# A change to a kernel

A Trainium2 kernel in raw Bass. Each change is traced through the code before it is run; then its result is given, and at the end why.

## The inputs

From the reference program:

~~~python
D_MODEL = 1024
BATCH = 1
SEQ = 512
DEPTH = 1
HEAD_DIM = 64
N_HEADS_NSA = 8
N_KV_NSA = 2
GROUP_NSA = N_HEADS_NSA // N_KV_NSA
N_HEADS_FOX = 8
MIX_WIDTH = (N_HEADS_NSA + N_HEADS_FOX) * HEAD_DIM
NSA_Q_W = N_HEADS_NSA * HEAD_DIM
NSA_KV_W = N_KV_NSA * HEAD_DIM
FOX_W = N_HEADS_FOX * HEAD_DIM
PROJ_SIZES = (NSA_Q_W, NSA_KV_W, NSA_KV_W, NSA_KV_W, NSA_KV_W, NSA_KV_W, NSA_KV_W,
              3 * N_HEADS_NSA, FOX_W, FOX_W, FOX_W, N_HEADS_FOX)
IN_WIDTH = sum(PROJ_SIZES)
D_FF = 2816
D_PLE = 256
ROPE_THETA = 500000.0
ROT_DIM = HEAD_DIM // 4
CMP_BLOCK = 32
CMP_STRIDE = 16
CMP_HIDDEN = 256
SEL_BLOCK = 64
SEL_TOPK = 16
WINDOW = 512
NSA_Q_BLOCK = 32
FOX_Q_BLOCK = 128
FORCED_SCORE = 1e6
EPS = 1e-6
NEG = -1e30
N_META = 16
HGRN_HEADS = 8
HGRN_EXPAND = 128
HGRN_FDIM = HGRN_HEADS * HGRN_EXPAND
HGRN_VDIM = D_MODEL
HGRN_HEAD_V = HGRN_VDIM // HGRN_HEADS
CONV_DIM = D_MODEL
CONV_WIDTH = 3
FFN_CONV_WIDTH = 3
CHUNK = 64
IN_TOTAL = sum(IN_SIZES)
def setup_inputs(seed=0):
    out = dict(first_inputs(seed))
    for name, value in second_inputs(seed + 1).items():
        if name != "x":
            out[name + "_2"] = value
    return out
def setup_inputs(seed=0):
    import zlib
    import numpy as np
    out = dict(_drawn_inputs(seed))
    spreads = {}
    factors = {'q_norm_nsa': 2.757,
     'k_norm_cmp': 3.819,
     'k_norm_slc': 5.796,
     'k_norm_win': 6.628,
     'cmp_pos_k': 8.0,
     'cmp_pos_v': 3.469,
     'ffn2_norm': 3.491,
     'ple_gate_norm': 6.872,
     'ple_norm': 2.844,
     'lb_param_2': 8.0,
     'attn_norm_w_2': 4.246,
     'hgrn_norm_w_2': 61.747,
     'ffn_norm_w_2': 26.692,
     'ffn_conv_b_2': 40.075,
     'final_norm_w_2': 7.79}
    for name, (base, spread) in spreads.items():
        noise = np.random.default_rng([zlib.crc32(name.encode()), seed]).standard_normal(out[name].shape)
        drawn = base * np.exp(spread * noise) if base else spread * noise
        out[name] = jnp.asarray(drawn.astype(out[name].dtype))
    for name, factor in factors.items():
        out[name] = (out[name] * factor).astype(out[name].dtype)
    return out
~~~

## The kernel

This version passes the check below. Parts that the changes do not touch are left out, as marked.

~~~python
from contextlib import ExitStack
import concourse.bass as bass
from concourse import mybir
F32 = mybir.dt.float32
F32R = mybir.dt.float32r
BF16 = mybir.dt.bfloat16
U8 = mybir.dt.uint8
ACT = mybir.ActivationFunctionType
ALU = mybir.AluOpType
AX_X = mybir.AxisListType.X
P = 128
D = 1024
KD = D // P
S = 512
M = 16
# ... lines 16 to 21 left out
NKV = 2
DP = 256
CB, CS = 32, 16
NC = (S - CB) // CS + 1
CH = 256
# ... lines 27 to 32 left out
VH = 8
HG = VH // 2
# ... lines 35 to 68 left out
        at = 0
# ... lines 70 to 86 left out
NSA_KEYS = [(b, t, g) for g in range(NKV) for b, t in enumerate((U_KS, U_KW))]
# ... lines 88 to 98 left out
def level_sequence():
    seq, b = [], 0
    for lv in range(-1, LEVELS):
        for n in range(VH):
            seq.append((lv, n, b % 7))
            b += 1
        if 1 << max(lv, 0) < M:
            seq.append((lv, META, 7))
    return seq
def meta_updates(lv):
    return 1 if lv < 0 else 0 if 1 << lv >= M else 3 if 2 << lv < M else 1
def level_updates():
    n, out = 0, {}
    for lv in range(-1, LEVELS):
        if lv >= 0:
            n += meta_updates(lv - 1)
            out[lv - 1, META] = n
        for g in range(2):
            n += 1
            out[lv, g] = n
# ... lines 119 to 125 stand in the diff
LEVEL_SEQ = level_sequence()
LEVEL_UP = level_updates()
FIRST_CP = 5
# ... lines 129 to 135 stand in the diff
    with ctx:
        place = {"end": 0}
        def area(nbytes):
            at = place["end"]
            place["end"] = at + (nbytes + 31) // 32 * 32
            return at
        base = (nc.sbuf_base + 31) // 32 * 32
        ctx.enter_context(nc.sbuf_tensor("slab", [P, SLAB // 4], F32))
        def at(name, shape, off, dt=F32):
            return nc.alloc_sbuf_tensor_at(name, shape, dt, offset=base + off)
        def sb(name, shape, dt=F32):
            n = 1 if dt == U8 else 2 if dt == BF16 else 4
            for x in shape[1:]:
                n *= x
            return at(name, shape, area(n), dt)
        h = sb("h", [P, KD, T])
        XN = area(2 * KD * T * 4)
        xh = at("xh", [P, KD, T], XN, F32R)
        xl = at("xl", [P, KD, T], XN + KD * T * 4, F32R)
        raw = sb("raw", [P, 2, UNIT])
        whi = sb("whi", [P, 2, UNIT], F32R)
        WLO = area(2 * UNIT * 4)
        wlo = at("wlo", [P, 2, UNIT], WLO, F32R)
        TMP = area(4 * T * 4)
        tmp = at("tmp", [P, 4, T], TMP)
        ident = sb("ident", [P, P])
        ident_b = sb("ident_b", [P, P], BF16)
        causal = sb("causal", [P, P], BF16)
        headones = sb("headones", [P, P])
        rot = sb("rot", [P, P])
        COS = area(2 * S * 4)
        cosb = at("cosb", [P, S], COS)
        sinb = at("sinb", [P, S], COS + S * 4)
        cmpneg = sb("cmpneg", [P, TT, 32], BF16)
        cmprow = sb("cmprow", [P, TT])
        levelmask = sb("levelmask", [P, 8, P], U8)
        cols = sb("cols", [P, 3, P])
        ones1 = sb("ones1", [P, 1])
        epsc = sb("epsc", [P, 1])
        warm = sb("warm", [P, 4])
        negones = sb("negones", [FL0 + NH, P])
        headsel = sb("headsel", [FL0 + NH, NH])
        forget_b = sb("forget_b", [FL0 + NH, 1])
        rbs = sb("rbs", [P, T])
        std = sb("std", [P, 112])
        rstd = sb("rstd", [P, 112])
        lb = sb("lb", [P, 2, 8])
        lbt = sb("lbt", [P, 4, 8])
        ttm = sb("ttm", [P, 2, VH, 8])
        AR = area(2 * FT * S * 4)
        act_h = at("act_h", [P, FT, S], AR, F32R)
        act_l = at("act_l", [P, FT, S], AR + FT * S * 4, F32R)
        x_tok = at("x_tok", [P, TT, D], AR)
        meta_tok = at("meta_tok", [M, D], AR + 16384)
        rows_t = at("rows_t", [P, 3, P], AR + 20480)
        levels_f = at("levels_f", [P, 8, P], AR + 22528)
        causal_f = at("causal_f", [P, P], AR + 26624)
        cmpneg_f = at("cmpneg_f", [P, TT, 32], AR + 27136)
# ... lines 194 to 205 stand in the diff
        kcr = at("kcr", [P, 64], R2 + 42496)
        vcmp = at("vcmp", [P, NKV, TT, HD], AR + U_KS * S * 4)
        cstat = sb("cstat", [P, 4, 2 * TT])
        gsig = at("gsig", [P, TT, 24], R2 + 43264)
        w2 = at("w2", [P, 2, 2, HD], R2 + 43776)
        stat = at("stat", [P, 4, 12], R2 + 44800)
        otok = at("otok", [P, TT, D], XN + 4096)
        qs = at("qs", [P, 2, S], AR + U_KC * S * 4, F32R)
        FOX_SLOT = (W_OUT1 + 1) % 2
        kfox = whi[:, FOX_SLOT, :].rearrange("p (e x s) -> p e x s", e=2, x=2)
        qfox = wlo[:, FOX_SLOT, 0:2 * S].rearrange("p (e s) -> p e s", e=2)
        negsel = at("negsel", [P, 4, P], AR + U_VW * S * 4, F32R)
        csplit = at("csplit", [P, S], AR + U_VS * S * 4, F32R)
        cum = at("cum", [NH, S], R2 + 38912)
        osq = at("osq", [P, S], XN + 28672)
        kch = at("kch", [P, 2, 64], R2 + 40960, F32R)
        flg = [at("flg_ln", [NH, S], R2 + 30720), at("flg_log", [NH, S], R2 + 36864), at("flg_in", [NH, S], R2 + 28672)]
        gateT1 = at("gateT1", [FL0 + NH, S], R2 + 40960)
# ... lines 224 to 226 left out
        plxl = at("plxl", [P, KD, T], AR + 45056 + KD * T * 4, F32R)
        out2h = at("out2h", [P, KD, T], AR + 16896, F32R)
        out2l = at("out2l", [P, KD, T], AR, F32R)
        rbsq = at("rbsq", [P, T], COS)
        gateT = at("gateT", [P, KD, S], AR)
        eT = at("eT", [P, KD, T], XN + KD * T * 4)
        p_tok = at("p_tok", [P, TT, DP], COS)
        p_h = at("p_h", [P, 2, S], COS, F32R)
        p_l = at("p_l", [P, 2, S], XN, F32R)
        Q = at("Q", [P, VH, T], AR)
        Fg = at("Fg", [P, VH, T], AR + 16896)
        V = at("V", [P, TT + 1, D], AR + 33792)
        GA = at("GA", [P, KD, T], AR + 54272)
# ... lines 240 to 246 stand in the diff
        Tev = at("Tev", [P, 4224], AR + 16896)
        Tod = at("Tod", [P, 4 * T], TMP)
        decays = at("decays", [P, UNIT], WLO + W_OUT2 % 2 * UNIT * 4)
        hgain = at("hgain", [P, KD, S], XN)
        y_tok = at("y_tok", [P, TT, D], AR + 4096)
        assert place["end"] <= SLAB, place["end"]
        ps = ctx.enter_context(nc.psum_tensor("ps", [P, 8, 512], F32))
        def sem(name):
            return ctx.enter_context(nc.semaphore(name))
        const_in = sem("const_in")
        ident_in = sem("ident_in")
        masks_in = sem("masks_in")
        gains_in = sem("gains_in")
# ... lines 260 to 309 left out
        urstd = sem("urstd")
        unorm = sem("unorm")
        urot = sem("urot")
        rope_step = sem("rope_step")
        k_hi = sem("k_hi")
        k_lo = sem("k_lo")
        q_hi = sem("q_hi")
        q_lo = sem("q_lo")
        fox_k_hi = sem("fox_k_hi")
        fox_k_lo = sem("fox_k_lo")
        fox_q_hi = sem("fox_q_hi")
        fox_q_lo = sem("fox_q_lo")
        vtr = sem("vtr")
        vf_ready = sem("vf_ready")
# ... lines 324 to 329 stand in the diff
        cmp_sq = sem("cmp_sq")
        cmp_step = sem("cmp_step")
        g_ready = sem("g_ready")
        gate_mm = sem("gate_mm")
        fl_step = sem("fl_step")
        fl_v = sem("fl_v")
        c_staged = sem("c_staged")
        score_done = sem("score_done")
        nmax_done = sem("nmax_done")
        cmax_done = sem("cmax_done")
        csum_done = sem("csum_done")
        vcmp_zero = sem("vcmp_zero")
        vcmp_ready = sem("vcmp_ready")
        exp_done = sem("exp_done")
# ... lines 344 to 398 left out
        def w_view(buf, slot, kt):
            return buf[:, slot, :].rearrange("p (k n) -> p k n", k=kt)
# ... lines 401 to 407 left out
        def made_decays(lv):
            n = S >> lv
            c = VH * (S // 2 - 2 * n)
            flat = Tod[:, 0:VH * n] if lv == 1 else decays[:, c:c + VH * n]
            return flat.rearrange("p (n b) -> p n b", n=VH)
# ... lines 413 to 435 left out
        def _(sp):
            def const(dst, src):
                sp.dma_start(dst, src).then_inc(const_in, 16)
# ... lines 439 to 450 left out
                r = 0
                for name, n in ROWS[t]:
                    sp.dma_start(rows_t[r:r + n, t, :], row_source(name)).then_inc(rows_in, 16)
                    r += n
            for name in HEAD_ROWS:
                for half in range(2):
                    sp.dma_start(rows_t[r:r + 1, 2, half * HD:(half + 1) * HD], a[name]).then_inc(rows_in, 16)
                r += 1
            for dst, src in ((levels_f, "k_levels"), (causal_f, "k_causal"), (cmpneg_f, "k_cmpneg")):
                sp.dma_start(dst[:], a[src]).then_inc(masks_in, 16)
            def constants_in():
                const(headones[:], a["k_headones"])
                const(rot[:], a["k_rot"])
                const(cosb[:], a["k_cos"])
# ... lines 465 to 470 stand in the diff
                sp.dma_start(w_view(raw, slot, kt), src).then_inc(raw_in[slot], 16)
            def col_unit(name):
                w = a[name][0].rearrange("(k p) n -> p k n", p=P)
                return lambda c: w[:, :, bass.ds(c, UC)]
            def up(first, wa, wb):
                wa, wb = col_unit(wa), col_unit(wb) if isinstance(wb, str) else wb
                s = first % 2
                if first == 0:
                    load(2, s, KD, wa(UC))
                    constants_in()
                    load(3, 1 - s, KD, wb(UC))
                with sp.Fori(2 if first == 0 else 0, F // UC) as i:
                    load(first + 2 * i, s, KD, wa(i * UC))
                    load(first + 2 * i + 1, 1 - s, KD, wb(i * UC))
# ... lines 485 to 501 left out
            def cmp_weights(n, half):
                w1_in = a[("cmp_k_w1", "cmp_v_w1")[n]][0].rearrange("(k p) n -> p k n", p=P)
                sp.dma_start(w1[:, n, 8 * half:8 * half + 8], w1_in[:, 8 * half:8 * half + 8]).then_inc(cmp_in[n], 16)
# ... lines 505 to 549 left out
        def _(pool):
# ... lines 551 to 553 left out
            def lo(u, slot, n=UNIT):
                pool.wait_ge(hi_ready, u + 1)
                for c in range(0, n, LO_PIECE):
                    d = slice(c, c + LO_PIECE)
# ... lines 558 to 566 left out
            for c in range(UNIT // LO_PIECE):
                d = slice(c * LO_PIECE, (c + 1) * LO_PIECE)
# ... lines 569 to 588 left out
            def q_lo_of(n, q, u, ready, done):
                e = n % 2
                d, other = slice(e * HD, (e + 1) * HD), slice((1 - e) * HD, (2 - e) * HD)
# ... lines 592 to 636 left out
        def _(act):
            def hi(u, slot, landed, used=None, n=UNIT):
# ... lines 639 to 641 left out
                nc.scalar.activation(whi[:, slot, 0:n], raw[:, slot, 0:n], ACT.Copy).then_inc(hi_ready, 1)
# ... lines 643 to 656 left out
            def rounded(w, n, dst, gain, c0):
                act.wait_ge(h_ready, KD * w + n + 1)
                nc.scalar.activation(dst[:, n, c0:T], h[:, n, c0:T], ACT.Copy, scale=col(gain, n)).then_inc(xh_ready, 1)
# ... lines 660 to 662 left out
            def ffn_up(g, first, conv=False, ahead=0, last=True):
                def step(i, ahead):
# ... lines 665 to 673 left out
                    for j in range(2):
                        act.wait_ge(prod_done, FT * g + 2 * i + j + 1)
                        nc.scalar.activation(act_h[:, bass.ds(2 * i + j, 1), :],
                                             tmp[:, 2 + j:3 + j, 0:S], ACT.Copy).then_inc(acth_done, 1)
# ... lines 678 to 708 left out
            nc.scalar.activation(cols[:, 0, 0:KD], ps[:, 1, 0:KD], ACT.Copy).then_inc(cols_ready, 1)
            act.wait_ge(cols_ready, 1)
            def hi_first_two():
                act.wait_ge(raw_in[1], 16)
                nc.scalar.activation(whi[:, 1, :], raw[:, 1, :], ACT.Copy).then_inc(hi_ready, 2)
            def first_hi():
                act.wait_ge(raw_in[0], 16)
                for c in range(UNIT // LO_PIECE):
                    d = slice(c * LO_PIECE, (c + 1) * LO_PIECE)
                    piece = nc.scalar.activation(whi[:, 0, d], raw[:, 0, d], ACT.Copy)
                    piece.then_inc(hi_piece, 1)
            for n in range(KD):
                act.wait_ge(h_ready, n + 1)
                nc.scalar.activation(xh[:, n, M:T], ps[:, X_BANK[n], :], ACT.Copy, scale=col("ffn1_norm", n)).then_inc(xh_ready, 1)
# ... lines 723 to 733 left out
            for t in range(3):
                r = KD if t == 0 else 0
                nc.scalar.activation(cols[:, t, r:NROWS[t]], ps[:, 4, t * P + r:t * P + NROWS[t]], ACT.Copy).then_inc(cols_ready, 1)
            nc.scalar.activation(h[:, :, 0:M], ps[:, 4, 384:384 + KD * M].rearrange("p (n m) -> p n m", n=KD), ACT.Copy).then_inc(meta_ready, 1)
# ... lines 738 to 749 left out
                t = NORMED[n]
                act.wait_ge(u_ready, taken(t))
                if n:
                    act.wait_ge(ussq, n)
                nc.scalar.activation(tmp[:, 0, 0:S], uT[:, t, :], ACT.Square).then_inc(usq, 1)
            def head_std(n):
                act.wait_ge(ussq, n + 1)
                if n:
                    act.wait_ge(unorm, n)
                nc.scalar.activation(tmp[:, 1, 0:S], ps[:, SUM_BANK, :], ACT.Sqrt, bias=epsc[:, 0:1], scale=1.0 / HD).then_inc(ustd, 1)
            def windows(t, kind):
                for par in range(2):
                    for g in range(NKV):
# ... lines 763 to 768 stand in the diff
                        if of == g:
                            nc.scalar.activation(ksel[e * HD:(e + 1) * HD, g, b, 0, :], uT[g * HD:(g + 1) * HD, t, :], ACT.Copy).then_inc(k_hi, 1)
            def values(n):
                act.wait_ge(vtr, n + 1)
                nc.scalar.activation(vtok[:, :, n * P:(n + 1) * P], ps[:, turn_bank(n), :].rearrange("p (i d) -> p i d", i=TT),
                                     ACT.Copy).then_inc(v_ready, 1)
            def fox_values(b):
                act.wait_ge(tiles_done, tile0(W_IN1) + 12 + 8 + b + 1)
                for i in range(2 * (b % 2), 2 * (b % 2) + 2):
                    nc.scalar.activation(vtok[:, i, 2 * P + b // 2 * UC:2 * P + (b // 2 + 1) * UC], ps[:, b, i % 2 * UC:(i % 2 + 1) * UC],
                                         ACT.Copy, scale=rstd[:, 1 + i:2 + i]).then_inc(vf_ready, 1)
            def stage_q(n):
                d = slice(n % 2 * HD, (n % 2 + 1) * HD)
                nc.scalar.activation(qs[d, n % 2, :], uT[d, U_QA + n // 2, :], ACT.Copy).then_inc(q_hi, 1)
            def stage_fox_q(n):
                d = slice(n % 2 * HD, (n % 2 + 1) * HD)
                nc.scalar.activation(qfox[d, n % 2, :], uT[d, U_QF + n // 2, :], ACT.Copy).then_inc(fox_q_hi, 1)
# ... lines 786 to 790 left out
            head_std(1)
            head_square_of(2)
            act.wait_ge(u_ready, taken(U_VC))
            windows(U_VC, 1)
            head_std(2)
            head_square_of(3)
            hi_one(GATE_UNIT, KD * P)
            head_std(3)
            head_square_of(4)
            head_std(4)
            head_square_of(5)
            act.wait_ge(rope_step, 3)
            windows(U_KC, 0)
            hi_one(W_IN1 + 6)
# ... lines 805 to 810 stand in the diff
            head_std(7)
            head_square_of(8)
# ... lines 813 to 820 stand in the diff
            for c in range(3):
                nc.scalar.activation(gsig[:, :, GATE_OF[c]:24:3], ps[:, SMALL_BANK, 0:TT * 24].rearrange("p (i n) -> p i n", i=TT)[:, :, c:24:3],
                                     ACT.Sigmoid).then_inc(g_ready, 1)
            act.wait_ge(fl_v, 2)
            nc.scalar.activation(flg[1][:], flg[0][:], ACT.Exp).then_inc(fl_step, 1)
# ... lines 826 to 831 stand in the diff
                    nc.scalar.activation(hid[:, 1 - n, mt, :, 0:NC], ps[:, SMALL_BANK, c0:c0 + NKV * NC].rearrange("p (g n) -> p g n", g=NKV),
                                         ACT.Silu).then_inc(hid_ready, 1)
            hi_one(W_IN1 + 10)
            head_square_of(10)
            keys_hi(1)
            head_std(10)
            head_square_of(11)
            act.wait_ge(cmp_mm, 2)
            nc.scalar.activation(kcsq[:], ps[:, SMALL_BANK, HID0:HID0 + 64], ACT.Square).then_inc(cmp_sq, 1)
            hi_one(W_IN1 + 11)
            head_std(11)
            head_square_of(12)
            act.wait_ge(cmp_mm, 3)
            nc.scalar.activation(kcr[:], ps[:, SMALL_BANK, HID0 + 192:HID0 + 256], ACT.Sqrt, bias=epsc[:, 0:1], scale=1.0 / HD).then_inc(cmp_sq, 1)
# ... lines 846 to 855 left out
            nc.scalar.activation(kch[:, 0, :], kcmp[:], ACT.Copy).then_inc(k_hi, 1)
            act.wait_ge(vcmp_zero, 1)
            for i in range(TT):
                r = slice(32 * i, 32 * i + 32)
                nc.scalar.activation(vcmp[r, :, i, :], ps[r, SMALL_BANK, HID0 + 64:HID0 + 192].rearrange("p (g d) -> p g d", g=NKV),
                                     ACT.Copy).then_inc(vcmp_ready, 1)
# ... lines 862 to 881 left out
            for s in range(NS + LAG_T):
# ... lines 883 to 907 left out
                if s >= LAG_T:
# ... lines 909 to 913 left out
                    nc.scalar.activation(probT[:, q % 3, 0:i + 1, :],
                                         ps[:, 3 + q % 3, 0:(i + 1) * P].rearrange("p (k q) -> p k q", k=i + 1),
                                         ACT.Copy).then_inc(ptev_done, 1)
# ... lines 917 to 921 left out
            for n in range(KD):
                act.wait_ge(otr, n + 1)
                gain = col("out_norm_nsa", n) if n < 4 else col("out_norm_fox", n - 4)
                nc.scalar.activation(mixh[:, n, M:T], ps[:, 4 + n % 4, :], ACT.Copy, scale=gain).then_inc(xh_ready, 1)
# ... lines 926 to 933 left out
            for e in range(2):
                nc.scalar.activation(p_h[:, e, :], ps[:, 4 + e, :], ACT.Copy).then_inc(ph_ready, 1)
            ffn_up(1, W_UP2, ahead=1, last=False)
            for n in range(KD):
                act.wait_ge(tiles_done, tile0(W_PLP) + n + 1)
                nc.scalar.activation(eT[:, n, M:T], ps[:, E_BANK[n], :], ACT.Copy).then_inc(e_ready, 1)
# ... lines 940 to 971 left out
            nc.scalar.activation(x_meta[:, :, 0:32], xh[:, :, 0:32].bitcast(F32), ACT.Copy).then_inc(xm_made, 1)
            nc.scalar.activation(x_meta[:, :, 32:48], xl[:, :, 0:M].bitcast(F32), ACT.Copy).then_inc(xm_made, 1)
# ... lines 974 to 988 left out
            def meta_rest(u):
# ... lines 990 to 992 left out
                nc.scalar.activation(vmeta[:, u % 2, :], ps[32:32 + M, 3 * (u % 2), 0:UC], ACT.Copy).then_inc(vm_copied, 1)
# ... lines 994 to 1000 left out
            for g in range(VH // 2):
                heads = slice(2 * g, 2 * g + 2)
                nc.scalar.activation(K[:, heads, :], Fg[:, heads, :], ACT.Copy, scale=-1.0, bias=1.0).then_inc(k_made, 1)
            hi_one(W_IN2 + 37)
            for idx, (lv, n, bank) in enumerate(LEVEL_SEQ):
                if FIRST_CP <= lv < 7:
                    act.wait_ge(lev_mm, idx + 1)
                    w = 1 << lv
                    for r in range(0, P, 2 * w):
                        last = nc.scalar.activation(Ad[r:r + w, n, :].rearrange("p (i t) -> p i t", i=TT)[:, :, r + w:r + 2 * w],
                                                    ps[r:r + w, bank, :].rearrange("p (i t) -> p i t", i=TT)[:, :, r + w:r + 2 * w], ACT.Copy)
                    last.then_inc(lev_cp, 1)
                if lv >= 7:
# ... lines 1014 to 1016 left out
                    nc.scalar.activation(dst, ps[:, bank, 0:w], ACT.Copy).then_inc(lev_cp, 1)
# ... lines 1018 to 1025 left out
            def out_rounded(n):
                act.wait_ge(normed, n + 1)
                nc.scalar.activation(out2h[:, n, :], GA[:, n, :], ACT.Copy).then_inc(xh_ready, 1)
            for n in range(VH + 3):
                if n < VH:
# ... lines 1031 to 1033 left out
                    nc.scalar.activation(Amx[:, n % 2, :], ps[0:M, 2 + n % 2, :], ACT.Copy).then_inc(amx_cp, 1)
# ... lines 1035 to 1040 left out
                if n in range(1, VH + 1):
# ... lines 1042 to 1052 left out
            for n in range(KD):
# ... lines 1054 to 1056 left out
                nc.scalar.activation(hgain[:, n, :], h[:, n, M:T], ACT.Copy, scale=col("final_norm_w_2", n)).then_inc(hg_ready, 1)
# ... lines 1058 to 1061 left out
            for i in range(TT):
                act.wait_ge(fT, i + 1)
                nc.scalar.activation(y_tok[:, i, 0:S], ps[:, i, :], ACT.Copy, scale=rstd[:, 1 + i:2 + i]).then_inc(f_ready[0], 1)
        @block.vector
        def _(dve):
# ... lines 1067 to 1201 left out
            def positions(n, kind):
                dve.wait_ge(blk_cp, 4 * (n + 1))
                t, r = column("cmp_pos_v" if kind else "cmp_pos_k")
                pos = cols[:, t, r:r + 16].unsqueeze(2).to_broadcast([P, 16, NC])
                for g in range(NKV):
                    nc.vector.tensor_tensor(blk[:, kind, :, g, 0:NC], blk[:, kind, :, g, 0:NC], pos, ALU.add).then_inc(blk_ready, 1)
            for n in range(5):
                take(n)
            dve.wait_ge(const_in, 16 * N_CONST)
# ... lines 1211 to 1218 left out
            take(7)
            positions(0, 1)
            head_norm(3)
            take(8)
            rope(1)
            head_norm(4)
            take(9)
            rope(2)
            head_norm(5)
            dve.wait_ge(tiles_done, used_count(GATE_UNIT))
            nc.vector.tensor_tensor(gateT1[:], ps[0:FL0 + NH, 2, :], rbs[0:FL0 + NH, M:T], ALU.mult).then_inc(u_ready, 1)
            positions(1, 0)
            rope(3)
            take_fox(0)
# ... lines 1233 to 1239 stand in the diff
            take_fox(2)
            dve.wait_ge(gate_mm, 1)
            dve.wait_ge(fl_v, 1)
            nc.vector.memset(hid[:], 0.0).then_inc(hid_zero, 1)
            nc.vector.scalar_tensor_tensor(flg[0][:], flg[2][:], -1.0, flg[2][:], ALU.mult, ALU.min).then_inc(fl_v, 1)
            rope(6)
            head_norm(7)
            take_fox(3)
            head_norm(8)
            take_fox(4)
            head_norm(9)
            take_fox(5)
# ... lines 1252 to 1257 stand in the diff
            for i in range(TT):
                gc = gsig[:, i, :].rearrange("p (n c) -> p n c", c=3)[:, :, GATE_OF[0]]
                nc.vector.tensor_scalar(gc, gc, cmprow[:, i:i + 1], None, ALU.mult).then_inc(gc_ready, 1)
            take_fox(6)
            head_norm(10)
            take_fox(7)
            head_norm(11)
            dve.wait_ge(vtr, 1)
            dve.wait_ge(fl_v, 4)
            nc.vector.tensor_scalar(csplit[:], rbs[:, M:T], 0.0, None, ALU.mult).then_inc(fl_v, 1)
            dve.wait_ge(fl_v, 5)
            nc.vector.tensor_copy(csplit[0:NH, :], cum[:]).then_inc(fl_v, 1)
            dve.wait_ge(fl_v, 6)
            nc.vector.tensor_tensor(csplit[FL0:FL0 + NH, :], cum[:], csplit[0:NH, :].bitcast(F32), ALU.subtract).then_inc(fl_v, 1)
# ... lines 1272 to 1275 left out
            nc.vector.scalar_tensor_tensor(kcmp[:], ps[:, SMALL_BANK, HID0:HID0 + 64], col("k_norm_cmp"), kcr[:], ALU.mult, ALU.mult).then_inc(cmp_step, 1)
# ... lines 1277 to 1486 left out
            for u in range(4):
                dve.wait_ge(tiles_done, used_count(W_IN2 + 32 + u))
                dve.wait_ge(vm_copied, u + 1)
                f = slice(u * UC, (u + 1) * UC)
# ... lines 1491 to 1512 left out
            nc.vector.memset(Am[:], 0.0).then_inc(am_zero, 1)
            dve.wait_ge(am_zero, 1)
            idx = 0
            def select(lv, last):
                nonlocal idx
                while True:
# ... lines 1519 to 1521 left out
                    if lv < 7 and n == META:
                        nc.vector.copy_predicated(Am[:], levelmask[0:M, lv + 1, 0:M].unsqueeze(1).to_broadcast([M, VH, M]),
                                                  ps[0:M, bank, 0:VH * M].rearrange("p (n m) -> p n m", n=VH)).then_inc(lev_sel, 1)
# ... lines 1525 to 1535 left out
            def meta_update(lv):
# ... lines 1537 to 1539 left out
                elif H < M:
                    mb = M // (2 * H)
                    mt = pairs(Fg, 0, M, 1)[:, :, :, :, 0] if lv == 0 else \
                        ttm[:, lv % 2, :, 0:2 * mb].rearrange("p n (b e) -> p n b e", e=2)
                    mk = pairs(K, 0, M, H)[:, :, :, 0, :]
                    link(nc.vector.tensor_tensor(mk, mk, mt[:, :, :, 1].unsqueeze(3).to_broadcast([P, VH, mb, H]), ALU.mult))
                    if 2 * H < M:
                        mq = pairs(Q, 0, M, H)[:, :, :, 1, :]
                        link(nc.vector.tensor_tensor(mq, mq, mt[:, :, :, 0].unsqueeze(3).to_broadcast([P, VH, mb, H]), ALU.mult))
                        link(nc.vector.tensor_tensor(ttm[:, (lv + 1) % 2, :, 0:mb], mt[:, :, :, 0], mt[:, :, :, 1], ALU.mult))
                assert up_n[0] == LEVEL_UP[lv, META]
            for lv in range(-1, LEVELS):
                H = 1 << max(lv, 0)
                for g in range(2):
                    heads = slice(HG * g, HG * (g + 1))
# ... lines 1555 to 1589 left out
            def meta_gated():
                gain = col("hgrn_norm_w_2")
                heads = lambda x: x.rearrange("p (n m) -> p n m", n=VH)
# ... lines 1593 to 1598 left out
            for n in range(VH + 2):
                if n == 1:
                    meta_gated()
                if n < VH:
                    head_scaled(n)
                if n in range(1, VH + 1):
# ... lines 1605 to 1623 left out
        def _(pe):
            mm = nc.tensor.matmul
            def products(j, e, slot, xs, splits, banks, k):
                wh, wl = w_view(whi, slot, KD), w_view(wlo, slot, KD)
                for q, (w, x) in enumerate(((wh, xs[0]), (wl, xs[0]), (wh, xs[1]))):
                    for c0, n, b in splits:
                        last = mm(ps[:, j * banks + b, 0:n], w[:, k, e * P:(e + 1) * P], x[:, k, c0:c0 + n],
# ... lines 1631 to 1676 left out
            def norm_sums(m, x_only, at_=0, total=3):
# ... lines 1678 to 1680 left out
                for i, c0 in enumerate(c0s):
                    last = mm(ps[:, SSQ, f + i:f + i + 1], tmp[:, total, c0:c0 + P], ones1[:], start=True, stop=True)
# ... lines 1683 to 1686 left out
            def spread(colof, x_only, bank):
                if x_only:
                    for i in range(TT):
                        last = mm(ps[:, bank, i * P:(i + 1) * P], colof(1 + i).to_broadcast([P, P]), ident[:], start=True, stop=True)
                    return last
                mm(ps[:, bank, 0:M], colof(0)[0:M].to_broadcast([M, P]), ident[0:M, 0:M], start=True, stop=True)
                for i in range(TT):
                    c = M + i * P
                    while c < M + (i + 1) * P:
# ... lines 1696 to 1698 left out
                        last = mm(ps[:, bank + b, c - b * HB:end - b * HB], colof(1 + i).to_broadcast([P, P]),
# ... lines 1700 to 1719 left out
            def ffn_down(g, first, conv=False):
# ... lines 1721 to 1736 left out
                def unit(u, slot, k, start=False, stop=False):
# ... lines 1738 to 1740 left out
                    for n in range(KD):
                        if start:
                            bank_free(n)
                        for e in range(2):
                            for q, (w, x) in enumerate(((wh, act_h), (wl, act_h), (wh, act_l))):
                                last = mm(ps[:, n, :], w[:, e, n * P:(n + 1) * P],
# ... lines 1747 to 1774 left out
            mm(ps[:, 0, 0:1], ident[:], ones1[:], start=True, stop=True).then_inc(tiles_done, 1)
# ... lines 1776 to 1803 left out
            def gate_tile():
# ... lines 1805 to 1807 left out
                for k in range(KD):
                    for q, (w, x) in enumerate(((gh, xh), (gl, xh), (gh, xl))):
                        last = mm(ps[:, 2, :], w[:, k, :], x[:, k, M:T], start=(k == 0 and q == 0), stop=(k == KD - 1 and q == 2))
# ... lines 1811 to 1816 left out
            def fox_values(b):
# ... lines 1818 to 1822 left out
                for i in range(2 * (b % 2), 2 * (b % 2) + 2):
                    for k in range(KD):
                        for q, (w, x) in enumerate(((wh, xh), (wl, xh), (wh, xl))):
                            last = mm(ps[:, b, i % 2 * UC:(i % 2 + 1) * UC], x[:, k, M + i * P:M + (i + 1) * P], w[:, k, :],
                                      start=(k == 0 and q == 0), stop=(k == KD - 1 and q == 2))
                last.then_inc(tiles_done, 1)
            def square_sum(n):
                pe.wait_ge(usq, n + 1)
                if n:
                    pe.wait_ge(ustd, n)
                mm(ps[:, SUM_BANK, :], headones[:], tmp[:, 0, 0:S], start=True, stop=True).then_inc(ussq, 1)
            def turned(n):
                t = ROPED[n]
                if t in NORMED:
                    pe.wait_ge(unorm, NORMED.index(t) + 1)
                else:
                    pe.wait_ge(u_ready, taken(t))
                if n >= 2:
                    pe.wait_ge(rope_step, 3 * n - 4)
                mm(ps[:, turn_bank(n), :], rot[:], uT[:, t, :], start=True, stop=True).then_inc(urot, 1)
            def hidden(n):
# ... lines 1844 to 1855 stand in the diff
                    last = nc.tensor.transpose(ps[:, SMALL_BANK, i * 24:(i + 1) * 24], gateT1[0:24, i * P:(i + 1) * P], ident[0:24, 0:24])
                last.then_inc(gate_mm, 1)
            def compressed():
                pe.wait_ge(hid_ready, 4)
                pe.wait_ge(cmp_out_in, 32)
                for e in range(2):
                    for kt in range(2):
                        last = mm(ps[e * HD:(e + 1) * HD, SMALL_BANK, HID0:HID0 + 64], w2[:, 0, kt, :],
                                  hid[:, 0, kt, :, :].rearrange("p g n -> p (g n)"), start=(kt == 0), stop=(kt == 1))
                last.then_inc(cmp_mm, 1)
                for g in range(NKV):
                    c0 = HID0 + 64 + 64 * g
                    for i in range(TT):
                        for kt in range(2):
                            last = mm(ps[32 * i:32 * i + 32, SMALL_BANK, c0:c0 + 64], hid[:, 1, kt, g, :], w2[:, 1, kt, :],
                                      start=(kt == 0), stop=(kt == 1))
                last.then_inc(cmp_mm, 1)
            def compressed_sum():
                pe.wait_ge(cmp_sq, 1)
                mm(ps[:, SMALL_BANK, HID0 + 192:HID0 + 256], headones[:], kcsq[:], start=True, stop=True).then_inc(cmp_mm, 1)
# ... lines 1876 to 1884 left out
            pe.wait_ge(const_in, 16 * N_CONST)
# ... lines 1886 to 1888 left out
            in_tile(6)
            square_sum(2)
            turned(0)
            in_tile(7)
            square_sum(3)
            turned(1)
            in_tile(8)
            square_sum(4)
            turned(2)
            in_tile(9)
            square_sum(5)
            gate_tile()
            turned(3)
            fox_tile(0)
# ... lines 1903 to 1908 stand in the diff
            fox_tile(2)
            square_sum(7)
            turned(6)
            fox_tile(3)
# ... lines 1913 to 1918 stand in the diff
            square_sum(10)
            compressed()
            fox_tile(7)
            square_sum(11)
            compressed_sum()
            fox_values(0)
            square_sum(12)
            values(0)
            fox_values(1)
            square_sum(13)
            values(1)
            fox_values(2)
            fox_values(3)
            for s in range(NS + LAG_V):
                if s < NS:
# ... lines 1934 to 1951 left out
                    if b == CMP:
                        mm(out_, ident_b[:], cmpneg[:].rearrange("p i k -> p (i k)"), start=True, stop=False, skip_group_check=True)
                        for t in range(TT):
                            for x in range(2):
                                last = mm(out_[:, 32 * t:32 * t + 32], q_[:, e, t * P:(t + 1) * P], kch[:, x, 32 * it:32 * it + 32],
                                          start=False, stop=(x == 1), skip_group_check=True)
                    else:
                        mm(ps[:, s % 3, w - P:w], ident_b[:], causal[:], start=True, stop=False, skip_group_check=True)
                        keys = [kfox[:, e, x, 0:w] if b == FOX else ksel[:, it, b, x, 0:w] for x in range(2)]
                        if b == FOX:
                            mm(out_, negsel[:, n % 4, :], csplit[:, 0:w], start=False, stop=False, skip_group_check=True)
                        for x in range(2):
                            last = mm(out_, q_[:, e, i * P:(i + 1) * P], keys[x], start=False, stop=(x == 1), skip_group_check=True)
# ... lines 1965 to 1978 left out
                if s >= LAG_V:
# ... lines 1980 to 1985 left out
                    if b == CMP:
                        if n == 0:
                            pe.wait_ge(vcmp_ready, TT)
                        last = mm(ps[:, 6 + q % 2, 0:TT * HD], probT[:, q % 3, 0, :], vcmp[:, n // 4].rearrange("p i d -> p (i d)"),
                                  start=True, stop=True)
                    else:
                        v0 = 2 * P + 2 * HD * (n // 2) if b == FOX else b * P + HD * (n // 4)
                        for k in range(i + 1):
                            last = mm(o, probT[:, q % 3, k, :], vtok[:, k, v0:v0 + 2 * HD], start=(k == 0), stop=(k == i))
                    last.then_inc(pv_done, 1)
            def turned_out(n):
                if n >= 4:
                    pe.wait_ge(xl_ready, 2 * KD + n - 3)
                for i in range(TT):
                    pe.wait_ge(diag_made, n // 4 * TT + i + 1)
                    last = mm(ps[:, 4 + n % 4, i * P:(i + 1) * P], otok[:, i, n * P:(n + 1) * P], diag[:, n // 4, i, :],
# ... lines 2002 to 2033 left out
            def embed(n, first, second):
                parts = [((wh, p_h), (wl, p_h)), ((wh, p_l),)]
                for part in range(2):
                    if not (first, second)[part]:
                        continue
                    for k in range(2):
                        for q, (w, x) in enumerate(parts[part]):
                            last = mm(ps[:, E_BANK[n], :], w[:, k, n * P:(n + 1) * P], x[:, k, :],
# ... lines 2042 to 2070 left out
            for u in range(4):
# ... lines 2072 to 2076 left out
                for g in range(TT + 1):
                    c0 = 0 if g == 0 else M + (g - 1) * P
                    for k in range(KD):
                        if g == 0:
                            if u == 0 and k == 0:
                                pe.wait_ge(xm_made, 2)
                            mm(ps[0:48, 3 * (u % 2), 0:UC], x_meta[:, k, :], wh[:, k, :], start=(k == 0), stop=False, skip_group_check=True)
                            mm(ps[0:32, 3 * (u % 2), 0:UC], xh[:, k, 0:32], wl[:, k, :], start=False, stop=(k == KD - 1), skip_group_check=True)
                            continue
                        for q, (w, x) in enumerate(((wh, xh), (wl, xh), (wh, xl))):
                            last = mm(ps[:, 3 * (u % 2) + g // 2, g % 2 * UC:(g % 2 + 1) * UC], x[:, k, c0:c0 + P], w[:, k, :],
# ... lines 2088 to 2091 left out
            for idx, (lv, n, bank) in enumerate(LEVEL_SEQ):
                if lv < 0:
                    pe.wait_ge(k_made, VH // 2 if n == META else n // 2 + 1)
# ... lines 2095 to 2109 left out
                xc = lambda i, k=1: slice(M + i * P, M + (i + k) * P)
                if n == META:
                    for m in range(VH):
                        last = mm(ps[0:M, bank, m * M:(m + 1) * M], K[:, m, 0:M], Q[:, m, 0:M], start=True, stop=True)
                elif lv < 7:
                    for i in range(TT):
                        last = mm(ps[:, bank, i * P:(i + 1) * P], K[:, n, xc(i)], Q[:, n, xc(i)], start=True, stop=True)
                elif lv == 7:
                    for i in range(2):
                        last = mm(ps[:, bank, i * P:(i + 1) * P], K[:, n, xc(2 * i)], Q[:, n, xc(2 * i + 1)], start=True, stop=True)
                else:
                    for i in range(2):
                        last = mm(ps[:, bank, i * 2 * P:(i + 1) * 2 * P], K[:, n, xc(i)], Q[:, n, xc(2, 2)], start=True, stop=True)
                last.then_inc(lev_mm, 1)
            pe.wait_ge(lev_up, LEVEL_UP[LEVELS - 1, META])
            pe.wait_ge(lev_cp, (LEVELS - FIRST_CP) * VH)
            pe.wait_ge(lev_sel, LEVEL_CP0)
            def meta_scores(n):
                if n >= 2:
                    pe.wait_ge(amx_cp, n - 1)
                mm(ps[0:M, 2 + n % 2, :], K[:, n, 0:M], Q[:, n, M:T], start=True, stop=True).then_inc(amx_mm, 1)
            def head_out(n):
                f = slice(n * P, (n + 1) * P)
# ... lines 2133 to 2135 left out
                for i in range(TT):
                    mm(o[:, i * P:(i + 1) * P], Ad[:, n, i * P:(i + 1) * P], V[:, 1 + i, f], start=(i == 0), stop=False, skip_group_check=True)
                for i in range(2):
                    mm(o[:, (2 * i + 1) * P:(2 * i + 2) * P], Tod[:, 64 + n * 256 + i * P:64 + n * 256 + (i + 1) * P], V[:, 1 + 2 * i, f],
                       start=False, stop=False, skip_group_check=True)
                for i in range(2):
                    for t in range(2):
                        c0 = 128 + n * 512 + i * 256 + t * P
                        mm(o[:, (2 + t) * P:(3 + t) * P], Tev[:, c0:c0 + P], V[:, 1 + i, f], start=False, stop=False, skip_group_check=True)
                pe.wait_ge(amx_cp, n + 1)
                for i in range(TT):
                    last = mm(o[:, i * P:(i + 1) * P], Amx[:, n % 2, i * P:(i + 1) * P], V[0:M, 0, f], start=False, stop=True, skip_group_check=True)
# ... lines 2148 to 2161 left out
            for n in range(VH):
                last = mm(ps[:, 7, n * M:(n + 1) * M], V[0:M, 0, n * P:(n + 1) * P], Am[:, n, :], start=True, stop=True)
            last.then_inc(meta_mm, 1)
            pe.wait_ge(lo_ready, W_OUT2 + 1)
            for n in range(VH + 2):
                if n < VH:
                    head_out(n)
                if n == 0:
                    pe.wait_ge(meta_sq, 1)
                    mm(ps[:, 7, P:2 * P], ones1[:, 0:1].to_broadcast([P, P]), rbs[:, 0:P], start=True, stop=True).then_inc(meta_mm, 1)
                if n + 2 < VH:
# ... lines 2173 to 2213 left out
def constants():
    import numpy as np
    f = np.float32
    r = np.arange(P)
    out = {"k_ident": np.eye(P, dtype=f)}
    out["k_causal"] = np.where(r[None, :] > r[:, None], f(NEG), f(0))
    out["k_headones"] = (r[:, None] // HD == r[None, :] // HD).astype(f)
    rot_dim = HD // 4
    half = rot_dim // 2
    turn = np.zeros((P, P), f)
    cos, sin = np.ones((P, S), f), np.zeros((P, S), f)
    inv = (500000.0 ** (-np.arange(0, rot_dim, 2, dtype=np.float64) / rot_dim)).astype(f)
    ang = (np.arange(S, dtype=f)[None, :] * inv[:, None]).astype(f)
    for b in range(0, P, HD):
        for j in range(half):
            turn[b + half + j, b + j] = -1.0
            turn[b + j, b + half + j] = 1.0
# ... lines 2231 to 2236 stand in the diff
    out["k_cmpneg"] = np.where(seen, f(0), f(NEG)).astype(f)
    out["k_cmprow"] = (t >= CB - 1).astype(f)
    out["k_headsel"] = np.concatenate([np.eye(NH, dtype=f), np.zeros((FL0 - NH, NH), f), np.eye(NH, dtype=f)])
    lev = np.zeros((P, 8, P), f)
    lev[:, 0] = np.eye(P, dtype=f)
    for l in range(7):
        w = 1 << l
        same = r[:, None] // (2 * w) == r[None, :] // (2 * w)
        lev[:, l + 1] = same & (r[:, None] // w % 2 == 0) & (r[None, :] // w % 2 == 1)
    out["k_levels"] = lev
    return out
def kernel(**inputs):
    import numpy as np
    import concourse.bacc as bacc
# ... lines 2251 to 2253 left out
    for name, v in [(n, inputs[n]) for n in _IN] + list(constants().items()):
        v = np.ascontiguousarray(v)
        arrays["in_" + name] = v
        a[name] = nc.dram_tensor("in_" + name, v.shape, mybir.dt.from_np(v.dtype), kind="ExternalInput").ap()
    out = nc.dram_tensor("out", (1, S, D), F32, kind="ExternalOutput").ap()
    build(nc, a, out)
    return run(nc, [arrays], core_ids=[0]).results[0]["out"]
~~~

## The check

Each version is built for the chip and then run in the instruction-level simulator with its race detector on. The run must end, and the outputs must be finite and agree with the reference within bounds. A version can fail by a data race, a semaphore race, a deadlock, NaN or inf, wrong values, a read of memory that it has not written, or a refusal by the build. The simulator fills memory that was never written with NaN and refuses most reads of bytes that still belong to an earlier tile.

## Change 1, to the kernel above

~~~diff
--- before.py
+++ after.py
@@ -119,7 +119,7 @@
     out[LEVELS - 1, META] = n
     return out
 SUM_BANK, SMALL_BANK = 4, 7
-HID0 = 128
+HID0, PART0 = 128, 256
 META = -1
 E_BANK = [6, 7, 0, 1, 4, 5, 6, 7]
 X_BANK = [2, 3, 4, 5, 6, 7, 2, 3]
@@ -129,7 +129,7 @@
 LEVEL_CP0 = sum(lv < FIRST_CP for lv, _, _ in LEVEL_SEQ)
 P2 = 5
 N_ROWS = sum(len(r) for r in ROWS[1:]) + 2 * len(HEAD_ROWS)
-N_CONST = 7
+N_CONST = 8
 SLAB = 212800
 def build(nc, a, out):
     ctx = ExitStack()
@@ -194,12 +194,13 @@
         uT = at("uT", [P, U_N, S], AR)
         R2 = AR + U_N * S * 4
         w1 = at("w1", [P, 2, 16, CH], R2)
-        blk = at("blk", [P, 2, 16, NKV, 32], R2 + 32768)
+        blk = at("blk", [P, 2, 16, NKV, NC], R2 + 32768)
         vtok = at("vtok", [P, TT, 768], R2)
         ksel = at("ksel", [P, NKV, 2, 2, S], R2 + 12288, F32R)
         prob = at("prob", [P, 3, S], R2 + 28672)
         probT = at("probT", [P, 3, TT, P], R2 + 34816)
         diag = at("diag", [P, 2, TT, P], R2 + 28672)
+        hpart = [at(f"hpart{kind}", [P, CH], R2 + 32768 + 4096 * kind + 2048) for kind in range(2)]
         hid = at("hid", [P, 2, 2, NKV, 32], R2 + 40960)
         kcmp = at("kcmp", [P, 64], R2 + 41984)
         kcsq = at("kcsq", [P, 64], R2 + 42240)
@@ -240,7 +241,9 @@
         YB = at("YB", [P, KD, T], AR + 71168)
         K = at("K", [P, VH, T], XN)
         Ad = at("Ad", [P, VH, S], XN + 16896)
-        Am = sb("Am", [M, VH, M])
+        AM = area(VH * M * 4)
+        Am = at("Am", [M, VH, M], AM)
+        fold = at("fold", [P, 64], AM)
         Amx = at("Amx", [M, 2, S], COS)
         vmeta = at("vmeta", [M, 2, UC], COS)
         x_meta = at("x_meta", [P, KD, 48], COS + T * 4, F32R)
@@ -324,6 +327,8 @@
         v_ready = sem("v_ready")
         blk_cp = sem("blk_cp")
         blk_ready = sem("blk_ready")
+        hid_part = sem("hid_part")
+        hpart_cp = sem("hpart_cp")
         hid_mm = sem("hid_mm")
         hid_ready = sem("hid_ready")
         cmp_mm = sem("cmp_mm")
@@ -465,6 +470,7 @@
                 const(sinb[:], a["k_sin"])
                 const(cmprow[:], a["k_cmprow"])
                 const(headsel[:], a["k_headsel"])
+                const(fold[:], a["k_fold"])
                 const(forget_b[FL0:FL0 + NH, :], a["b_forget"].rearrange("a n -> n a"))
             def load(u, slot, kt, src):
                 sp.wait_ge(lo_ready, u - 1)
@@ -763,6 +769,12 @@
                         s0 = uT[g * HD:(g + 1) * HD, t, par:par + 1]
                         win = bass.AP(tensor=s0.tensor, offset=s0.offset, ap=[s0.ap[0], [2, CB // 2], [CS, NC]])
                         nc.scalar.activation(blk[par * HD:(par + 1) * HD, kind, :, g, 0:NC], win, ACT.Copy).then_inc(blk_cp, 1)
+            def hidden_parts(n):
+                act.wait_ge(hid_part, n + 1)
+                for e in range(2):
+                    r = slice(64 * e, 64 * e + NKV * NC)
+                    last = nc.scalar.activation(hpart[1 - n][r, :], ps[r, SMALL_BANK, PART0:PART0 + CH], ACT.Copy)
+                last.then_inc(hpart_cp, 1)
             def keys_hi(g):
                 for b, t, of in NSA_KEYS:
                     for e in range(2):
@@ -805,6 +817,7 @@
             head_std(5)
             hi_one(W_IN1 + 7)
             head_square_of(6)
+            hidden_parts(0)
             hi_one(W_IN1 + 8)
             head_std(6)
             head_square_of(7)
@@ -813,8 +826,8 @@
             hi_one(W_IN1 + 9)
             head_std(8)
             head_square_of(9)
+            hidden_parts(1)
             act.wait_ge(rope_step, 3 * len(ROPED))
-            act.wait_ge(hid_mm, 4)
             keys_hi(0)
             head_std(9)
             act.wait_ge(gate_mm, 1)
@@ -826,6 +839,7 @@
             act.wait_ge(fl_step, 1)
             nc.scalar.activation(flg[0][:], flg[1][:], ACT.Ln, bias=1.0).then_inc(fl_step, 1)
             act.wait_ge(hid_zero, 1)
+            act.wait_ge(hid_mm, 4)
             for n in range(2):
                 for mt in range(2):
                     c0 = HID0 + HD * (2 * n + mt)
@@ -1233,7 +1247,7 @@
             rope(4)
             take_fox(1)
             dve.wait_ge(u_ready, 11)
-            dve.wait_ge(hid_mm, 2)
+            dve.wait_ge(hid_part, 1)
             nc.vector.tensor_scalar(flg[2][:], gateT1[FL0:FL0 + NH, :], forget_b[FL0:FL0 + NH, 0:1], None, ALU.add).then_inc(fl_v, 1)
             rope(5)
             head_norm(6)
@@ -1252,6 +1266,7 @@
             dve.wait_ge(fl_step, 2)
             nc.vector.scalar_tensor_tensor(flg[1][:], flg[2][:], 0.0, flg[0][:], ALU.min, ALU.subtract).then_inc(fl_v, 1)
             dve.wait_ge(fl_v, 3)
+            dve.wait_ge(hid_mm, 2)
             nc.vector.tensor_tensor_scan(cum[:], ones1[0:8, 0:1].to_broadcast([8, S]), flg[1][:], 0.0,
                                          ALU.mult, ALU.add).then_inc(fl_v, 1)
             dve.wait_ge(g_ready, 3)
@@ -1844,12 +1859,19 @@
                 kind = 1 - n
                 pe.wait_ge(cmp_in[kind], 32)
                 pe.wait_ge(blk_ready, 2 * (n + 1))
+                if n:
+                    pe.wait_ge(hpart_cp, n)
+                for kt in range(16):
+                    r = slice(64 * (kt % 2), 64 * (kt % 2) + NKV * NC)
+                    last = mm(ps[r, SMALL_BANK, PART0:PART0 + CH], blk[:, kind, kt].rearrange("p g n -> p (g n)"), w1[:, kind, kt, :],
+                              start=(kt < 2), stop=(kt >= 14))
+                last.then_inc(hid_part, 1)
+            def hidden_sum(n):
+                pe.wait_ge(hpart_cp, n + 1)
                 for mt in range(2):
                     c0 = HID0 + HD * (2 * n + mt)
-                    for kt in range(16):
-                        last = mm(ps[:, SMALL_BANK, c0:c0 + NKV * NC], w1[:, kind, kt, mt * P:(mt + 1) * P], blk[:, kind, kt, :, 0:NC],
-                                  start=(kt == 0), stop=(kt == 15))
-                    last.then_inc(hid_mm, 1)
+                    mm(ps[:, SMALL_BANK, c0:c0 + NKV * NC], hpart[1 - n][:, mt * P:(mt + 1) * P], fold[:, 0:NKV * NC],
+                       start=True, stop=True).then_inc(hid_mm, 1)
             def gates_turned():
                 pe.wait_ge(u_ready, 11)
                 for i in range(TT):
@@ -1903,6 +1925,7 @@
             hidden(0)
             turned(4)
             fox_tile(1)
+            hidden_sum(0)
             square_sum(6)
             turned(5)
             gates_turned()
@@ -1913,6 +1936,7 @@
             square_sum(8)
             hidden(1)
             fox_tile(4)
+            hidden_sum(1)
             square_sum(9)
             fox_tile(5)
             fox_tile(6)
@@ -2231,6 +2255,7 @@
             for d in (j, half + j):
                 cos[b + d], sin[b + d] = np.cos(ang[j]), np.sin(ang[j])
     out["k_rot"], out["k_cos"], out["k_sin"] = turn, cos, sin
+    out["k_fold"] = ((r[:, None] % 64 == np.arange(64)[None, :]) & (r[:, None] % 64 < NKV * NC)).astype(f)
     t = np.arange(S).reshape(TT, P).T
     n = np.arange(32)
     seen = (n[None, None, :] < NC) & (CS * n[None, None, :] + CB - 1 <= t[:, :, None])
~~~

### Trace

1. Hunks in order.
- `PART0 = 256`: columns 256..511 of `SMALL_BANK` (7).
- `N_CONST` 7 to 8, on `const_in`.
- `blk` last dim 32 to `NC`.
- New `hpart[kind]`, `[128, 256]` fp32, at `R2 + 32768 + 4096*kind + 2048`.
- `Am` gets a named area `AM`; `fold` `[128, 64]` aliases it.
- New semaphores `hid_part`, `hpart_cp`.
- One more constant DMA, into `fold`.
- ScalarE `hidden_parts(n)`: bank 7 to `hpart[1-n]`, two row ranges.
- Calls `hidden_parts(0)`, `hidden_parts(1)`; `act.wait_ge(hid_mm, 4)` moves from before `keys_hi(0)` to before the Silu loop.
- VectorE: `hid_mm, 2` becomes `hid_part, 1` before the `flg[2]` write; `hid_mm, 2` added before the scan into `cum`.
- TensorE `hidden` swaps operands and writes two partition halves; new `hidden_sum` folds them; two calls added.
- Host constant `k_fold`.

2. Numbers. `NC = (512-32)//16+1 = 31`. `NKV*NC = 62`. `blk` per kind is 16·2·31·4 = 3968 bytes. Relative to `R2`: kind 0 covers 32768..36736 and kind 1 covers 36736..40704. One `kt` slice is 248 bytes. `hpart[0]` covers 34816..35840, inside kind 0 (kt 8..12). `hpart[1]` covers 38912..39936, inside kind 1 (offset 2176, kt 8..12). `AM` is 8·16·4 = 512 bytes, the same as the old `sb`; `fold` takes 256 of them. The slab total does not change.

3. `const_in`. Seven constant DMAs were counted by `N_CONST = 7`; the added `const(fold[:], ...)` gives 8, so 128. `pe.wait_ge(const_in, 16 * N_CONST)` precedes `hidden_sum(0)`, so `fold` has landed. Does `memset(Am[:])` collide with reads of `fold`? VectorE waits `hid_mm, 2`, and `gc` waits `g_ready`; the memset sits behind `dve.wait_ge(tiles_done, used_count(W_IN2 + 32 + u))`, which counts matmuls issued after `hidden_sum(1)`. The Trainium skill, "TensorE: Matmul & The Clock Gate", states that matmuls start and end in program order, so that wait covers both folds.

4. `hidden(0)` by hand, kind 1. kt=0 writes partitions 0..61, start true. kt=1 writes 64..125, start true. kt=2 and kt=8 write 0..61 and add. kt=14 and kt=15 stop. The stationary operand is `[128, 62]`, contiguous now that the last dim is 31; the moving operand is `[128, 256]`; the output is 62×256, start partition 0 or 64. Does the start at kt=1 clear the bits of kt=0? The Trainium skill, "PSUM — Partial Sum Buffer", gives the cleared region as the bank times the quadrants written. kt=0 touches quadrants 0,1 and kt=1 touches 2,3, so both groups survive. `hid_part` becomes 1.

5. PSUM overlap in bank 7. `hidden_sum` outputs: n=0 at columns 128..189 and 192..253; n=1 at 256..317 and 320..381. The n=1 outputs overlap the partial columns 256..511. `pe.wait_ge(hpart_cp, 2)` holds them until the copy out has finished. `hidden(1)` overwrites the partials of n=0 only after `hpart_cp >= 1`. The starts in `hidden(1)` clear bits, not data, so columns 128..253 still hold the n=0 result for the Silu loop, which waits `hid_mm, 4`. `gates_turned` writes columns 0..95 after `hidden_sum(0)`, which waited for `hidden_parts(0)`. The Sigmoid reads come after `hidden_parts(1)` on ScalarE; `hidden_sum(1)` may then write columns 256..381 while the Sigmoid reads columns 0..95 of the same bank. The bytes are disjoint, but by the same page the bank and quadrant are shared, and no printed wait separates them after the move of `hid_mm, 4`. This is a possible bank conflict, later than `hidden_sum(0)`.

6. Who writes `hpart` before the first read? `hidden_parts(n)` writes `r = slice(64*e, 64*e + 62)`: rows 0..61 and 64..125. Rows 62, 63, 126 and 127 are never written under the name `hpart`. `hidden_sum(n)` reads `hpart[1 - n][:, mt * P:(mt + 1) * P]`, all 128 partitions, as the stationary operand. What do those four rows hold? `windows` writes `blk[par*HD:(par+1)*HD, kind, :, g, 0:NC]` for par 0,1 and g 0,1, which fills all 128 partitions and every byte of the kind. `positions` rewrites them. So for `hpart[1]`, bytes 38912..39936 on rows 62, 63, 126, 127 were last written as `blk`, are finite, and still belong to `blk`. `k_fold` is zero on rows with `r % 64 >= 62`, so the arithmetic is right: finite times zero adds nothing. The read itself is still a read, under `hpart1`, of bytes that belong to the earlier tensor `blk`. The simulator refuses such a read. It happens in `hidden_sum(0)`, mt=0, on every schedule.

7. Is the write into `hpart[1]` ordered after the reads of `blk` kind 1? `act.wait_ge(hid_part, 1)` follows the kt=15 matmul, the last reader. `positions(0, 1)` finished before, through `blk_ready >= 2`. `hpart[0]` likewise sits behind `hid_part >= 2`. `hpart[1]` lies wholly above 36736, so kind 0, read later by `hidden(1)`, is not damaged.

8. `hpart_cp` rises on the second copy only. ScalarE's queue is strict FIFO; whether the first copy has landed when the second completes, the Trainium skill does not say for this engine in those words. The rows are disjoint, and this step does not come to a finding.

9. Moved VectorE wait. `flg[2]` covers 28672..30720, inside `w1` kind 1 (16384..32768). Its last reader is `hidden(0)`, so `hid_part >= 1` is the right guard. `flg[0]` at 30720 follows `fl_v, 1`. `flg[1]` covers 36864..38912, in `blk` kind 1, ending where `hpart[1]` begins; ScalarE writes it after `fl_v >= 2`, hence after `hid_part >= 1`. `cum` covers 38912..40960 on rows 0..7, over `hpart[1]`; the added `hid_mm, 2` orders it after both reads in `hidden_sum(0)`.

10. Removed ScalarE wait. `keys_hi(0)` writes `ksel` from 12288, over `w1`. The old `hid_mm, 4` guarded it. Now `hidden_parts(1)` waits `hid_part >= 2` just before, and that is the end of all `w1` reads. `prob`, `probT` over `hpart[0]` are written after the Silu loop's `hid_mm, 4`.

11. Deadlock? `hidden_parts(0)` needs `hidden(0)`, issued before `fox_tile(1)`. ScalarE's earlier `head_square_of(6)` needs `ussq >= 6` from `square_sum(5)`, ahead of `hidden(0)`. `hidden_sum(0)` needs only that copy; `square_sum(6)` comes after and its `usq` is already raised. For n=1, `head_std(8)` needs `square_sum(8)` and `head_square_of(9)` needs `ussq >= 9`, both ahead of `hidden(1)`. Which `take_fox` feeds `taken(NORMED[9])` is in lines left out. From the printed lines no cycle forms.

12. Weighing. Operand shapes, counts and aliases close in steps 3, 4, 7, 9 and 10. The fault of step 6 is certain on every schedule and is met first: `hidden_sum(0)` reads four rows of `hpart1` that were never written under that name and still hold `blk`. The bank sharing of step 5 is later and only possible. The forecast is a stop on a read of another tile's bytes at the first fold matmul.

Verdict before the run: it reads memory that it has not written, or goes out of bounds (chance of passing: 17 in 100).

### Result

The version read memory that it had not written, or went out of bounds.

~~~text
RuntimeError: Attempt to read data for sbuf tensor hpart1_96 (id: 54) accessed memory that's potentially conflicting with
  - blk_89 (line 145, 
~~~

## Trying a fix

Step 6 found this fault: `hidden_sum` reads all 128 partitions of `hpart1`, while rows 62, 63, 126 and 127 still belong to `blk`. The message, cut after `line 145, `, names `hpart1_96` and `blk_89`. The copy must write every row; zero rows of `fold` cancel the stale finite PSUM values.

~~~diff
--- before.py
+++ after.py
@@ -772,8 +772,5 @@
             def hidden_parts(n):
                 act.wait_ge(hid_part, n + 1)
-                for e in range(2):
-                    r = slice(64 * e, 64 * e + NKV * NC)
-                    last = nc.scalar.activation(hpart[1 - n][r, :], ps[r, SMALL_BANK, PART0:PART0 + CH], ACT.Copy)
-                last.then_inc(hpart_cp, 1)
+                nc.scalar.activation(hpart[1 - n][:], ps[:, SMALL_BANK, PART0:PART0 + CH], ACT.Copy).then_inc(hpart_cp, 1)
             def keys_hi(g):
                 for b, t, of in NSA_KEYS:
~~~

One copy writes all of `hpart` for both kinds and carries the single `hpart_cp` increment. Its four spare PSUM rows were filled earlier, since `X_BANK` includes bank 7, and `k_fold` zeroes them. No count or space changes. The Sigmoid follows `head_std(9)`, which needs `square_sum(9)`, issued after `hidden_sum(1)`, so step 5's bank overlap is excluded. The risk is a refusal of the stale PSUM rows or a hidden second fault; passing is likely. Chance of passing: 82 in 100.

The patched version passed the check.

The run confirms that one full-height copy removes the refusal and that the stale PSUM rows are accepted; the patched version was not run on a chip. The patch cures the fault: every row read under `hpart` is now written under it. It gives up no part of the change, but still relies on finite leftovers in bank 7. The matmuls that fill the spare rows through `X_BANK` stand in lines left out; the printed code shows ScalarE reading `ps[:, X_BANK[n], :]`, and the run accepted the rows. "The copy must write every row" is too strong: folds that read just the written rows would avoid the refused bytes too.

## Why change 1 failed

The rule comes from the check: most reads of bytes that still belong to an earlier tile are refused, and this one was, even though a zero factor follows. Before the change `hidden` read these bytes under their own name, as `blk[:, kind, kt, :, 0:NC]`, which `windows` had filled on all partitions.

By the code only the checker objects: those rows hold finite `blk` values, ordered through `blk_ready`, and `k_fold` is zero there (not run on a chip).

The trace in hindsight. Step 6 decided it, by the right cause. Step 5 is false in "no printed wait separates them": on ScalarE `head_std(9)` stands before the Sigmoid loop and waits `ussq >= 10`, which `square_sum(9)` raises, and TensorE issues `square_sum(9)` after `hidden_sum(1)`. Matmuls end in program order, so the Sigmoid reads follow both fold writes, and the bank conflict that step 12 repeats as possible does not arise. Step 10 errs in a detail: `prob` covers 28672..34816 and ends where `hpart[0]` begins, so of the two only `probT` lies over it. Step 11 rested on left-out lines for `taken(NORMED[9])`; the pass of the patched version shows no deadlock there. The doubt of step 8, one increment for two copies, falls away in the patched version, where one copy carries the increment.

To carry over. When a new tensor is placed over an older one and filled only in part, compare the bytes written under the new name, row by row, with the bytes every reader names, including those later multiplied by zero.
